# A change to a kernel

A Trainium2 kernel in raw Bass. Each change is traced through the code before it is run; then its result is given, and at the end why.

## The inputs

From the reference program:

~~~python
D_MODEL = 1024
BATCH = 1
SEQ = 256
DEPTH = 2
A_HEADS = 16
A_KV_HEADS = 4
A_HEAD_DIM = 64
A_REP = A_HEADS // A_KV_HEADS
IDX_HEADS = 8
IDX_DIM = 64
IDX_TOPK_MAX = 256
Q_BLOCK = 128
A_Q = A_HEADS * A_HEAD_DIM
A_KV = A_KV_HEADS * A_HEAD_DIM
A_IN = A_Q + 2 * A_KV + IDX_HEADS * IDX_DIM + IDX_DIM + IDX_HEADS
A_SPLITS = (A_Q, A_Q + A_KV, A_Q + 2 * A_KV, A_Q + 2 * A_KV + IDX_HEADS * IDX_DIM,
            A_Q + 2 * A_KV + IDX_HEADS * IDX_DIM + IDX_DIM)
B_HEADS = 4
B_DK = D_MODEL // 2 // B_HEADS
B_DV = D_MODEL // B_HEADS
B_GATE_RANK = 16
B_GATE_TAU = 16.0
B_CHUNK = 64
B_QK = B_HEADS * B_DK
B_V = B_HEADS * B_DV
B_IN = 2 * B_QK + 2 * B_V + B_GATE_RANK
B_SPLITS = (B_QK, 2 * B_QK, 2 * B_QK + B_V, 2 * B_QK + 2 * B_V)
D_FF = 4 * D_MODEL
ROPE_THETA = 500000.0
ROT_DIM = A_HEAD_DIM // 4
LN_EPS = 1e-5
RMS_EPS = 1e-6
DN_ALPHA = (2 * DEPTH) ** 0.25
DN_BETA = (8 * DEPTH) ** -0.25
N_A_LAYERS = (DEPTH + 1) // 2
N_B_LAYERS = DEPTH // 2
DEPTH_2 = 1
def setup_inputs(seed=0):
    out = dict(first_inputs(seed))
    for name, value in second_inputs(seed + 1).items():
        if name != "x":
            out[name + "_2"] = value
    return out
def setup_inputs(seed=0):
    import zlib
    import numpy as np
    out = dict(_drawn_inputs(seed))
    spreads = {}
    factors = {'b_b_a': 4.426,
     'b_g_norm': 8.0,
     'b_fgt_2': 32.856,
     'lam_q1_2': 4.431,
     'lam_k1_2': 3.186,
     'lam_k2_2': 2.822,
     'diff_norm_2': 2.768,
     'b_glu_2': 7.302,
     'conv_dw_b_2': 3.971,
     'conv_ln_g_2': 2.797,
     'conv_ln_b_2': 8.0,
     'b_gate_2': 8.0,
     'ffn_dw_b_2': 3.892}
    for name, (base, spread) in spreads.items():
        noise = np.random.default_rng([zlib.crc32(name.encode()), seed]).standard_normal(out[name].shape)
        drawn = base * np.exp(spread * noise) if base else spread * noise
        out[name] = __import__('jax').numpy.asarray(drawn.astype(out[name].dtype))
    for name, factor in factors.items():
        out[name] = (out[name] * factor).astype(out[name].dtype)
    return out
~~~

## The kernel

This version passes the check below. Parts that the changes do not touch are left out, as marked.

~~~python
import numpy as np
import concourse.bass as bass
from concourse import mybir
from concourse.alu_op_type import AluOpType as ALU
from contextlib import ExitStack
P = 128
S = 256
D = 1024
DB = D // P
RING = 4
UT = 16
UW = UT * P
# ... lines 13 to 45 left out
def plan():
    job, last, n = {}, {}, [0]
    def add(name, i=0, unit=None, banks=1):
        job[name, i] = n[0]
        n[0] += banks
        if unit:
            last[U0[unit] + i] = n[0] - 1
    def units(name, count, banks=1):
        for i in range(count):
            add(name, i, name, banks)
    def norm(name, mean=False):
        if mean:
            add(name + "_mean")
        add(name + "_sq"); add(name + "_rstd")
    units("iq", 2); add("ik"); add("iw"); add("rope", 0); add("rope", 1); add("rope", 2)
    units("k", 1); units("v", 1); add("rope", 3)
# ... lines 62 to 69 stand in the diff
            units(f"up{layer}{half}", 8); units(f"dn{layer}{half}", 8)
        norm(f"ln{2 * layer + 1}", True)
        if layer == 0:
            units("gq", 2); units("gk", 2); add("alow"); add("gate_a", 0); add("gate_a", 1)
            units("gv", 4)
            for l in range(7):
# ... lines 76 to 102 left out
JOB, LAST = plan()
# ... lines 104 to 141 left out
def build(nc, units_d, x_d, mem_d, pos_d, vec_d, const_d, narrow_a_d, narrow_b_d, narrow_f_d, w_a2_d, b_fgt_d, lam_d, out_d):
# ... lines 143 to 146 left out
    with ctx:
        def sem(name):
            return ctx.enter_context(nc.semaphore(name))
        def sbuf(name, shape, dt=f32, where=ctx):
            return where.enter_context(nc.sbuf_tensor(name, shape, dt))
# ... lines 152 to 169 left out
        ident, ones = const("ident"), const("ones", 0, P)
        lg = [sbuf(f"lg{i}", [P, 2, S]) for i in range(2)]
        pr = [sbuf(f"pr{i}", [P, 2, S]) for i in range(2)]
        pT = [sbuf(f"pT{i}", [P, 4, P]) for i in range(2)]
        nmax = sbuf("nmax", [P, 2, 2])
        rsum = sbuf("rsum", [P, 2, 2])
        rinv = sbuf("rinv", [P, 2])
        squares_of = pr + lg
        def stage(*tensors):
# ... lines 179 to 189 stand in the diff
            ("sqr0", [P, 2, S]), ("sqr1", [P, 2, S]))
        relu, sqr = [relu0, relu1], [sqr0, sqr1]
        narrow_b, w_a2, alow, gqT, gkT, gv_tok, rgate, gtmp, bcum, decay, qk, attnT, state1, state2 = stage(
            ("narrow_b", [P, DB, 16]), ("w_a2", [16, 512]), ("alow", [16, S]), ("gqT", [P, 4, S]), ("gkT", [P, 4, S]),
            ("gv_tok", [P, 2, D]), ("rgate", [P, 8, S]), ("gtmp", [P, 4, S]), ("bcum", [P, 4, S]), ("decay", [P, 4, S]),
            ("qk", [P, 8, S]), ("attnT", [P, 8, 64]), ("state1", [P, 4, S]), ("state2", [P, 4, S]))
        attnD = z[:, 4:8, :].rearrange("p a (b s) -> p (a b) s", s=P)
        state = [bcum, state1, state2]
        (narrow_f, aqT, gate, fqT, fkT, fv_tok, upad, conv, scpad, sgate, mtmp0, mtmp1, bhi, blo, lamv, lamt, fgt, fc,
         bfg) = stage(
            ("narrow_f", [P, DB, 8]), ("aqT", [P, 4, S]), ("gate", [P, 8, S]), ("fqT", [P, 4, S]), ("fkT", [P, 4, S]),
# ... lines 201 to 207 left out
        memT, xkT, xv_tok, xqT = stage(
            ("memT", [P, DB, S]), ("xkT", [P, 4, S]), ("xv_tok", [P, 2, 512]), ("xqT", [P, 4, S]))
        gh, gl, fpad0, fpad1, fconv, fth, fy = stage(
# ... lines 211 to 213 left out
        lin = [ctx.enter_context(nc.psum_tensor(f"lin{i}", [P, 2, S], f32)) for i in range(RING)]
        att = [ctx.enter_context(nc.psum_tensor(f"att{i}", [P, 512], f32)) for i in range(4)]
        raw_full = [sem(f"raw_full{i}") for i in range(RING)]
        hi_ready = sem("hi_ready")
        lo_ready = sem("lo_ready")
        job_done = sem("job_done")
        evac = [sem(f"evac{i}") for i in range(RING)]
        x_loaded, consts_loaded, vec_loaded = sem("x_loaded"), sem("consts_loaded"), sem("vec_loaded")
        pos_loaded, narrow_a_loaded, gla_loaded = sem("pos_loaded"), sem("narrow_a_loaded"), sem("gla_loaded")
        mix_loaded, mem_loaded, out_stored = sem("mix_loaded"), sem("mem_loaded"), sem("out_stored")
        split_hi, split_lo = sem("split_hi"), sem("split_lo")
        reduced, trig = sem("reduced"), sem("trig")
        roped, kswapped = sem("roped"), sem("kswapped")
# ... lines 227 to 232 stand in the diff
        softplus = sem("softplus")
        gr_tanh, lvl_arg, lvl_exp, lvl_qk, attn_acc = sem("gr_tanh"), sem("lvl_arg"), sem("lvl_exp"), sem("lvl_qk"), sem("attn_acc")
        state_psum, state_ready = sem("state_psum"), sem("state_ready")
        kd_ready, q_decayed, gla_squared, gla_y = sem("kd_ready"), sem("q_decayed"), sem("gla_squared"), sem("gla_y")
        fg_soft, fc_ready = sem("fg_soft"), sem("fc_ready")
        lam_dot, lam_exp = sem("lam_dot"), sem("lam_exp")
        ya_squared, b_y, b_hi, b_lo = sem("ya_squared"), sem("b_y"), sem("b_hi"), sem("b_lo")
        mixed, conv_done, conv_normed, conv_tanh = sem("mixed"), sem("conv_done"), sem("conv_normed"), sem("conv_tanh")
        ff_conv, ff_tanh, ff_y, ff_hi, ff_lo = sem("ff_conv"), sem("ff_tanh"), sem("ff_y"), sem("ff_hi"), sem("ff_lo")
        dve_step, act_step = sem("dve_step"), sem("act_step")
# ... lines 243 to 248 left out
        SPLIT = counts([(e, 4) for e in ("x", "ao", "mlp0", "gla", "go", "mlp1", "mix", "out", "mem", "xq")] + [("xo", 2), ("ffn", 4)])
# ... lines 250 to 264 left out
        def evacuated(eng, j, g=None):
            eng.wait_ge(evac[j % RING], per(j // RING + 1, g, 1))
        def filled(eng, j, g=None):
            eng.wait_ge(job_done, per(j + 1, g, RING))
        class Chain:
            def __init__(self, eng, s):
                self.eng, self.sem, self.n, self.g, self.step = eng, s, 0, None, 0
            def link(self, ins):
                ins.then_inc(self.sem, 1)
                self.n += 1
                self.eng.wait_ge(self.sem, per(self.n, self.g, self.step))
            def enter(self, g, step):
                self.g, self.step, self.first = g, step, self.n
# ... lines 278 to 286 stand in the diff
        def att_blocks(u):
# ... lines 288 to 300 stand in the diff
        def free_after(u, kinds):
            return u - 1 if u and UNITS_ATT[u][0] in kinds and UNITS_ATT[u - 1][0] in kinds else u
        block = ctx.enter_context(nc.Block())
        @block.sync
        def _(sp):
            def load(u):
# ... lines 307 to 320 left out
        def _(pe):
            mm = nc.tensor.matmul
            def bank(j, g=None):
                if j >= RING:
                    evacuated(pe, j - RING, g)
                return lin[j % RING]
# ... lines 327 to 334 left out
            def unit_up(u, j, g=None):
# ... lines 336 to 340 left out
                last.then_inc(job_done, 1)
            def unit_first(u, j, event, g=None):
# ... lines 343 to 349 left out
                last.then_inc(job_done, 1)
            def unit_down(u, j, first, g=None):
# ... lines 352 to 357 left out
                last.then_inc(job_done, 1)
            def unit_tok(u, j):
                arrived(u)
                o = bank(j)
                for t in range(2):
                    for k in range(DB):
                        at = slice(t * P, (t + 1) * P)
                        last = three(o[:, t, :], (xh[:, k, at], xl[:, k, at]), tile(u, 2 * k, 2), k == 0, k == DB - 1)
                last.then_inc(job_done, 1)
            def unit_wide(u, j, a):
                arrived(u)
                for b in range(2):
# ... lines 370 to 373 left out
                    last.then_inc(job_done, 1)
# ... lines 375 to 391 left out
            def square_sum(name, blocks=DB):
                o = bank(JOB[name + "_sq", 0])
                for c in range(blocks // 2):
                    added = c in PAIRS.get(name, ())
                    if added:
                        pe.wait_ge(paired, PAIRED[name] + PAIRS[name].index(c) + 1)
# ... lines 398 to 401 left out
                last.then_inc(job_done, 1)
            def spread(name, i=0, heads=1):
                pe.wait_ge(inv_ready, INV[name] + 1)
                o = bank(JOB[name + "_rstd", i])
                for n in range(heads):
                    for t in range(2):
                        col = 2 * (i * heads + n) + t
                        last = mm(o[:, n, t * P:(t + 1) * P], inv[:, col:col + 1].broadcast_to([P, P]), ident, start=True, stop=True)
                last.then_inc(job_done, 1)
# ... lines 411 to 414 left out
                spread(name)
                keep_warm(11)
            def layer_norm(name):
                keep_warm(5)
                pe.wait_ge(z_summed, SUMMED[name] + DB)
                mm(bank(JOB[name + "_mean", 0])[:, 0, :], ones, zsum[:], start=True, stop=True).then_inc(job_done, 1)
# ... lines 421 to 438 stand in the diff
                        mm(o, fqT[r, i // 2, q], fkT[r, i // 2, 0:w], start=True, stop=False)
                        last = mm(o, ident[0:8, i:i + 1].broadcast_to([8, P]), fc[:, 0:w], start=False, stop=True)
                    else:
                        last = mm(o, xqT[:, i, q], xkT[:, i, :], start=True, stop=True)
                last.then_inc(lg_ready, 1)
            def att_transpose(u):
                pe.wait_ge(p_ready, u + 1)
                if u:
                    pe.wait_ge(pT_sb, u)
                for n, (m, b) in enumerate(att_blocks(u)):
                    last = nc.tensor.transpose(att[2][:, n * P:(n + 1) * P], pr[u % 2][:, m, b * P:(b + 1) * P], ident)
                last.then_inc(pT_psum, 1)
# ... lines 451 to 463 stand in the diff
                    last = mm(o, v, pT[u % 2][:, n, :], start=b == 0, stop=b == att_keys(u, m) // P - 1)
                last.then_inc(pv_psum, 1)
            def att_step(s, u0, n):
                if s < n:
                    att_logits(u0 + s)
                if 2 <= s < n + 2:
# ... lines 470 to 475 stand in the diff
            o = bank(JOB["ik", 0])
            for k in range(DB):
                last = mm(o[:, 0, :], narrow_a[:, k, 0:P], h[:, k, :], start=k == 0, stop=k == DB - 1)
            last.then_inc(job_done, 1)
            o = bank(JOB["iw", 0])
            for t in range(2):
                for k in range(DB):
                    last = mm(o[:, t, 0:8], h[:, k, t * P:(t + 1) * P], narrow_a[:, k, P:P + 8], start=k == 0, stop=k == DB - 1)
            last.then_inc(job_done, 1)
            def rope(r, raw_jobs, src):
                for j in raw_jobs:
                    evacuated(pe, j)
                o = bank(JOB["rope", r])
                n = src.shape[1]
                mm(o[:, 0:n, :], const("perm"), src, start=True, stop=True).then_inc(job_done, 1)
            rope(0, [JOB["iq", 0]], iqT[:, 0:2, :])
            rope(1, [JOB["iq", 1]], iqT[:, 2:4, :])
            rope(2, [JOB["ik", 0]], ikT[:])
            ups("k")
            unit_tok(U0["v"], JOB["v", 0])
            rope(3, [JOB["k", 0]], kT[:])
            pe.wait_ge(roped, 3)
            for i in range(6):
                o = bank(JOB["idx", i])
                t, heads = (0, range(i, 8, 2)) if i < 2 else (1, [(0, 2), (4, 6), (1, 3), (5, 7)][i - 2])
                w = P * (t + 1)
                for n, hd in enumerate(heads):
                    r = slice(64 * (hd % 2), 64 * (hd % 2) + 64)
# ... lines 504 to 515 stand in the diff
            def mlp(layer):
                for half in range(2):
                    up, dn = f"up{layer}{half}", f"dn{layer}{half}"
                    with pe.Fori(0, 2) as g:
                        for i in range(RING):
                            if half == i == 0:
# ... lines 522 to 533 left out
            o = bank(JOB["alow", 0])
            for k in range(DB):
                last = mm(o[0:16, 0, :], narrow_b[:, k, :], h[:, k, :], start=k == 0, stop=k == DB - 1)
            last.then_inc(job_done, 1)
            evacuated(pe, JOB["alow", 0])
            for i in range(2):
# ... lines 540 to 543 left out
                last.then_inc(job_done, 1)
            for i in range(4):
                unit_tok(U0["gv"] + i, JOB["gv", i])
            def level(l):
# ... lines 548 to 550 left out
                for hd in range(4):
                    for c in range(4):
                        at = slice(c * 64, c * 64 + 64)
                        both = qk[:, 4 * (l % 2) + hd, at]
                        keys, queries = (both, both) if l < 6 else (gkT[:, hd, at], gqT[:, hd, at])
                        last = mm(o[64 * (c % 2):64 * (c % 2) + 64, hd * 2 + c // 2, :], keys, queries, start=True, stop=True)
                last.then_inc(job_done, 1)
# ... lines 558 to 564 left out
            for t in range(2):
# ... lines 566 to 568 left out
                last.then_inc(job_done, 1)
# ... lines 570 to 577 left out
            for c in range(3):
                t, r = c // 2, slice(64 * (c % 2), 64 * (c % 2) + 64)
                for i in range(2):
# ... lines 581 to 584 left out
                    last.then_inc(state_psum if c else job_done, 1)
            for t in range(2):
                for i in range(2):
# ... lines 588 to 592 left out
                    for n in range(2):
                        hd = 2 * i + n
                        for dv in range(2):
                            at = slice(hd * S + dv * P, hd * S + dv * P + P)
# ... lines 597 to 600 left out
                    last.then_inc(job_done, 1)
# ... lines 602 to 607 left out
            last.then_inc(job_done, 1)
# ... lines 609 to 621 left out
            last.then_inc(job_done, 1)
# ... lines 623 to 640 left out
            for i in range(1, 4):
                unit_up(U0["gate0"] + i, JOB["gate0", i])
                att_step(10 + i, ATT0["D"], 16)
                if i == 1:
# ... lines 645 to 648 left out
                    last.then_inc(job_done, 1)
# ... lines 650 to 664 left out
            for i in range(4):
                unit_up(U0["gate1"] + i, JOB["gate1", i])
                if i == 1:
# ... lines 668 to 671 left out
                    last.then_inc(job_done, 1)
# ... lines 673 to 712 left out
            banks = [bank(JOB["xo", 0] + b) for b in range(2)]
            for c in range(2):
                have("xo", c + 1)
                for b in range(2):
# ... lines 717 to 719 left out
                    if c:
                        last.then_inc(job_done, 1)
# ... lines 722 to 729 left out
            for n in range(DB * FB):
# ... lines 731 to 738 left out
                if k == FB - 1:
                    last.then_inc(job_done, 1)
            norm("post_ffn", 0)
        @block.scalar
        def _(act):
# ... lines 744 to 746 left out
            def two(t, c):
                return t[:, 2 * c:2 * c + 2, :]
            def high_part(u, g=None, used=None):
# ... lines 750 to 752 left out
                if u >= RING:
                    act.wait_ge(job_done, per(LAST[u - RING] + 1 if used is None else used, g, RING))
                f(whi[u % RING][:], raw[u % RING][:], ACT.Copy).then_inc(hi_ready, 1)
# ... lines 756 to 761 left out
            def copy(name, i, dst, scale=1.0):
                unit(name, i)
                j = JOB[name, i]
                f(dst, lin[j % RING][:], ACT.Copy, scale=scale).then_inc(evac[j % RING], 1)
            def split(event, src, ready, n=4):
                for c in range(n):
                    ready(c)
                    f(two(xh, c), two(src, c), ACT.Copy).then_inc(split_hi, 1)
# ... lines 770 to 778 left out
            def deviation(name, over, eps, n=2):
# ... lines 780 to 785 left out
                f(dev[:, 0:n], sums, ACT.Sqrt, scale=1.0 / over, bias=eps).then_inc(evac[j % RING], 1)
# ... lines 787 to 801 left out
            def att_exp(u):
                act.wait_ge(neg_ready, u + 1)
                if u >= 2:
                    act.wait_ge(pT_psum, u - 1)
                for m in range(2):
                    w = att_keys(u, m)
                    last = f(pr[u % 2][:, m, 0:w], lg[u % 2][:, m, 0:w], ACT.Exp, scale=-1.0, bias=nmax[:, u % 2, m:m + 1],
                             accum_out=rsum[:, u % 2, m:m + 1])
                last.then_inc(exp_done, 1)
            def att_transposed(u):
# ... lines 812 to 815 left out
                f(pT[u % 2][:, 0:n, :], att[2][:, 0:n * P].rearrange("p (n q) -> p n q", q=P), ACT.Copy).then_inc(pT_sb, 1)
            def att_result(u):
                act.wait_ge(pv_psum, u + 1)
                n = 1 if UNITS_ATT[u][0] == "D" else 2
                f(att_out(u), att[3][att_rows(u), 0:n * P], ACT.Copy).then_inc(o_done, 1)
            def att_step(s, u0, n):
                if 2 <= s < n + 2:
                    att_transposed(u0 + s - 2)
                if s < n:
                    att_exp(u0 + s)
                if 3 <= s < n + 3:
                    att_result(u0 + s - 3)
# ... lines 828 to 832 left out
            split("x", h, lambda c: act.wait_ge(x_loaded, 16))
# ... lines 834 to 843 left out
            filled(act, j)
            f(ikT[:, 0, :], lin[j % RING][:, 0, :], ACT.Copy).then_inc(evac[j % RING], 1)
            copy("k", 0, kT[:])
            copy("v", 0, v_tok[:])
            for i in range(6):
                j = JOB["idx", i]
                filled(act, j)
                if i >= 2:
                    act.wait_ge(idx_acc, i - 1)
# ... lines 853 to 861 stand in the diff
                for half in range(2):
                    up, dn = f"up{layer}{half}", f"dn{layer}{half}"
                    base = 8 * (2 * layer + half)
                    with act.Fori(0, 2) as g:
                        for i in range(RING):
                            j = JOB[up, i]
                            high_part(U0[up] + i + AHEAD, g, j)
                            filled(act, j, g)
                            f(relu[i % 2][:], lin[j % RING][:], ACT.Relu).then_inc(evac[j % RING], 1)
                            act.wait_ge(sqr_done, per(base + i + 1, g, RING))
                            f(fh[:, bass.ds(g * 8 + 2 * i, 2), :], sqr[i % 2][:], ACT.Copy).then_inc(fhi, 1)
# ... lines 873 to 885 left out
            f(alow[:], lin[j % RING][0:16, 0, :], ACT.Copy).then_inc(evac[j % RING], 1)
# ... lines 887 to 890 left out
            f(decay[:], decay[:], ACT.Ln, bias=one).then_inc(softplus, 1)
            def gla_fill(name, i):
                unit(name, i)
                f(two(rgate, i), lin[JOB[name, i] % RING][:], ACT.Tanh, scale=0.5).then_inc(gr_tanh, 1)
            def level_decay(l):
                act.wait_ge(lvl_arg, l + 1)
                f(decay[:], gtmp[:], ACT.Exp, scale=1.0 / 16).then_inc(lvl_exp, 1)
# ... lines 898 to 907 left out
            f(decay[:], bcum[:], ACT.Exp, scale=1.0 / 16).then_inc(lvl_exp, 1)
            f(gtmp[:], gtmp[:], ACT.Exp, scale=-1.0 / 16).then_inc(lvl_exp, 1)
# ... lines 910 to 912 left out
            for t in range(2):
                j = JOB["kd", t]
                filled(act, j)
                f(kd_tok[:, t, :], lin[j % RING][:].rearrange("p a s -> p (a s)"), ACT.Copy).then_inc(evac[j % RING], 1)
            for t in range(2):
                for i in range(2):
                    j = JOB["gla_o", 2 * t + i]
                    filled(act, j)
                    f(qk[:, 4 * i:4 * i + 4, t * P:(t + 1) * P], lin[j % RING][:].rearrange("p a (b s) -> p (a b) s", s=P), ACT.Copy).then_inc(evac[j % RING], 1)
# ... lines 922 to 929 left out
            split("go", qk, lambda c: evacuated(act, JOB["gla_rstd", c // 2]) if c % 2 else act.wait_ge(gla_y, c // 2 + 1))
# ... lines 931 to 944 left out
            f(fc[:], fc[:], ACT.Ln, bias=one[0:8, :]).then_inc(fg_soft, 1)
            act.wait_ge(lam_dot, 2)
            f(lamt[:, 2:4], lamt[:, 0:2], ACT.Exp).then_inc(lam_exp, 1)
# ... lines 948 to 956 left out
            def branch_split(n, src, ready):
                for c in range(2):
                    ready(c)
                    f(two(bhi, c), two(src, c), ACT.Copy).then_inc(b_hi, 1)
# ... lines 961 to 967 left out
            for s in range(10):
                if s < 4:
                    unit("c", s)
                    j = JOB["c", s]
                    if s % 2 == 0:
                        if s:
                            evacuated(act, JOB["c", s - 1])
                        for m in range(2):
                            last = f(mtmp[0][:, m, :], lin[j % RING][:, m, :], ACT.Tanh, scale=0.5, bias=hvec[:, 36 + s + m:37 + s + m])
                        last.then_inc(evac[j % RING], 1)
                else:
# ... lines 979 to 981 left out
                    if i % 3 == 0:
                        if i:
                            evacuated(act, JOB["s", i - 2])
                        f(mtmp[1][:], lin[j % RING][:], ACT.Copy).then_inc(evac[j % RING], 1)
                    elif i % 3 == 2:
                        f(two(sgate, i // 3), lin[j % RING][:], ACT.Copy).then_inc(evac[j % RING], 1)
                att_step(s, ATT0["D"], 16)
            att_step(10, ATT0["D"], 16)
            gates(0, 0)
            act.wait_ge(o_done, 24)
            for i in range(2):
                f(two(z, i), two(aqT, i), ACT.Square).then_inc(ya_squared, 1)
            for i in range(1, 4):
                if i == 3:
                    branch_split(0, aqT, lambda c: evacuated(act, JOB["ya_rstd", c]))
                gates(0, i)
                att_step(10 + i, ATT0["D"], 16)
                if i == 1:
                    deviation("ya", P, eps_rms, 8)
            for i in range(2):
                high_part(U0["br0"] + i + AHEAD)
                att_step(14 + i, ATT0["D"], 16)
            for i in range(4):
# ... lines 1005 to 1007 left out
                if i == 0:
                    branch_split(1, sgate, lambda c: act.wait_ge(b_y, c + 1))
                att_step(16 + i, ATT0["D"], 16)
            passed("br3")
            for i in range(4):
                if i < 2:
                    act.wait_ge(mixed, 4 + 2 * i + 2)
                gates(1, i)
                if i == 0:
                    branch_split(2, fqT, lambda c: act.wait_ge(o_done, 32))
                elif i == 1:
                    squares("conv", conv, is_centered("conv", 2), 2)
                elif i == 2:
                    deviation("conv", 512, eps_rms)
            for i in range(2):
                act.wait_ge(conv_normed, i + 1)
                if i == 0:
                    act.wait_ge(mixed, 8)
                f(mtmp[i][:], two(conv, i), ACT.Tanh, scale=0.5).then_inc(conv_tanh, 1)
            passed("br1")
            for i in range(4):
# ... lines 1029 to 1031 left out
                if i == 0:
                    branch_split(3, conv, lambda c: act.wait_ge(b_y, 2 + c + 1))
            passed("br2")
            split("out", z, lambda c: act.wait_ge(mixed, 12 + c + 1))
            act.dma_start(memT[:], mem_d).then_inc(mem_loaded, 16)
            for i in range(4):
                if i == 2:
                    deviation("mem", D, eps_rms)
# ... lines 1040 to 1057 left out
            split("xo", xqT, lambda c: act.wait_ge(o_done, ATT0["X"] + 2 * c + 2), 2)
            passed("xo")
            for c in range(4):
                j = JOB["xo", 0] + c
                filled(act, j)
                f(two(z, c), lin[j % RING][:], ACT.Copy).then_inc(evac[j % RING], 1)
# ... lines 1064 to 1069 left out
            for s in range(FB + 2):
                if s < FB:
# ... lines 1072 to 1076 left out
                    f(fpad[u % 2][:, :, 2:], lin[j % RING][:], ACT.Copy).then_inc(evac[j % RING], 1)
                if 1 <= s < FB + 1:
# ... lines 1079 to 1082 left out
                    f(fth[:, u % 2, :], fconv[:, u % 2, 0, :], ACT.Tanh, scale=0.5).then_inc(ff_tanh, 1)
                if s >= 2:
                    u = s - 2
                    act.wait_ge(ff_y, u + 1)
                    f(gh[:, u, :], fy[:, u % 2, :], ACT.Copy).then_inc(ff_hi, 1)
# ... lines 1088 to 1092 left out
        def _(dve):
# ... lines 1094 to 1096 left out
            def two(t, c):
                return t[:, 2 * c:2 * c + 2, :]
# ... lines 1099 to 1103 left out
            def read_out(ins, j):
                ins.then_inc(evac[j % RING], 1)
# ... lines 1106 to 1115 left out
            def inverse(name, n=2):
# ... lines 1117 to 1121 left out
                v.reciprocal(inv[:, 0:n], dev[:, 0:n]).then_inc(inv_ready, 1)
            def center(name, t, width, n=4):
                j = JOB[name + "_mean", 0]
                p = psum(j)
                for c in range(n):
                    ins = v.scalar_tensor_tensor(out=two(t, c), in0=over(p[:, 0, :]), scalar=-1.0 / width, in1=two(t, c), op0=ALU.mult, op1=ALU.add)
# ... lines 1128 to 1134 left out
            def scale(name, c, src, dst, g_name, i=0):
                j = JOB[name + "_rstd", 0]
                p = psum(j)
                for m in (2 * c, 2 * c + 1):
                    ins = v.scalar_tensor_tensor(out=dst[:, m, :], in0=src[:, m, :], scalar=vcol(g_name, i + m), in1=p[:, 0, :], op0=ALU.mult, op1=ALU.mult)
# ... lines 1140 to 1143 left out
            def layer_norm(name, layer, event, g_name, b_name):
                def bias(m):
                    return vcol(b_name, DB * layer + m)
                def low_biased(c):
                    dve.wait_ge(split_hi, SPLIT[event] + c + 1)
                    for m in (2 * c, 2 * c + 1):
                        ins = v.scalar_tensor_tensor(out=xl[:, m, :], in0=z[:, m, :], scalar=bias(m), in1=xh[:, m, :].bitcast(f32), op0=ALU.add, op1=ALU.subtract)
# ... lines 1151 to 1175 left out
            def rms_residual(name, g_name):
# ... lines 1177 to 1179 left out
                for c in range(4):
                    for m in (2 * c, 2 * c + 1):
                        ins = v.scalar_tensor_tensor(out=z[:, m, :], in0=z[:, m, :], scalar=vcol(g_name, m), in1=p[:, 0, :], op0=ALU.mult, op1=ALU.mult)
# ... lines 1183 to 1185 left out
                        elif m % 2:
# ... lines 1187 to 1192 left out
            def residual(name, norm):
                for i in range(4):
                    low_part(U0[name] + i + AHEAD)
                    j = JOB[name, i]
                    read_out(v.scalar_tensor_tensor(out=two(z, i), in0=two(h, i), scalar=ALPHA, in1=psum(j)[:], op0=ALU.mult, op1=ALU.add), j)
                    evacuated(dve, j)
                    for m in (2 * i, 2 * i + 1):
                        add_up(m, SUMMED[norm] + m + 1)
            def att_neg(u):
                k, i, t = UNITS_ATT[u]
                dve.wait_ge(lg_ready, u + 1)
                if u >= 2:
# ... lines 1205 to 1213 stand in the diff
                    last = v.tensor_tensor_reduce(out=lg[u % 2][:, m, 0:w], in0=att_scores(u, m), in1=mask, scale=-(128 if k == "X" else 64) ** -0.5,
                                                  scalar=3.0e38, op0=ALU.add, op1=ALU.min, accum_out=nmax[:, u % 2, m:m + 1])
                last.then_inc(neg_ready, 1)
            def att_scale(u):
                dve.wait_ge(exp_done, u + 1)
                if u:
                    dve.wait_ge(p_ready, u)
                link(v.reciprocal(rinv[:], rsum[:, u % 2, :]))
                p0, p1 = [pr[u % 2][:, m, 0:att_keys(u, m)] for m in range(2)]
                if UNITS_ATT[u][0] == "D":
# ... lines 1224 to 1230 left out
            def att_step(s, u0, n):
                if s < n:
                    att_neg(u0 + s)
                if 1 <= s < n + 1:
                    att_scale(u0 + s - 1)
# ... lines 1236 to 1261 left out
            def rope(r, dst):
                j = JOB["rope", r]
                n = dst.shape[1]
                p = psum(j)
                read_out(v.tensor_tensor(rtmp[:, 0:n, :], p[:, 0:n, :], over(sinT, n), ALU.mult), j)
                link(v.tensor_tensor(dst, dst, over(cosT, n), ALU.mult))
                evacuated(dve, j)
                v.tensor_tensor(dst, dst, rtmp[:, 0:n, :], ALU.add).then_inc(roped, 1)
                dve.wait_ge(roped, r + 1)
# ... lines 1271 to 1278 left out
            v.tensor_copy(kswap[0:64, :, :], kT[64:128, :, :]).then_inc(kswapped, 1)
            v.tensor_copy(kswap[64:128, :, :], kT[0:64, :, :]).then_inc(kswapped, 1)
            for i in range(6):
# ... lines 1282 to 1284 left out
                for n, hd in enumerate(heads):
                    first = i in (0, 2) and n == 0
                    ins = v.scalar_tensor_tensor(out=work[:, t, 0:w], in0=rbuf[i % 2][:, n * w:(n + 1) * w], scalar=iw[:, t, hd:hd + 1],
# ... lines 1288 to 1293 left out
            for t in range(2):
                w = P * (t + 1)
                for _ in range(TOPK // 8):
                    link(v.max(top8[:], work[:, t, 0:w]))
                    link(v.match_replace(work[:, t, 0:w], top8[:], work[:, t, 0:w], TAKEN))
                link(v.tensor_scalar(selbias[:, t, 0:w], work[:, t, 0:w], TAKEN, NEG, ALU.not_equal, ALU.mult))
# ... lines 1300 to 1311 stand in the diff
            layer_norm("ln0", 0, "mlp0", "ln_mix_g", "ln_mix_b")
            def mlp(layer):
                for half in range(2):
                    up, dn = f"up{layer}{half}", f"dn{layer}{half}"
                    base = 8 * (2 * layer + half)
                    with dve.Fori(0, 2) as g:
                        for i in range(RING):
# ... lines 1319 to 1322 left out
                            at = bass.ds(g * 8 + 2 * i, 2)
                            v.tensor_tensor(fl[:, at, :], sqr[i % 2][:], fh[:, at, :].bitcast(f32), ALU.subtract).then_inc(flo, 1)
                    with dve.Fori(0, 2) as g:
                        for i in range(RING):
# ... lines 1327 to 1330 left out
                            if half == 0:
                                ins = v.scalar_tensor_tensor(out=z[:, m, :], in0=h[:, m, :], scalar=ALPHA, in1=p[:, 0:1, :], op0=ALU.mult, op1=ALU.add)
                            else:
                                ins = v.tensor_tensor(z[:, m, :], z[:, m, :], p[:, 0:1, :], ALU.add)
# ... lines 1335 to 1367 left out
            def level_pairs(l):
# ... lines 1369 to 1372 left out
                for side, src in ((0, gkT), (1, gqT)):
                    part = [t.rearrange("p a (n two w) -> p (a n) two w", two=2, w=half)[:, :, side, :] for t in (qk[:, 4 * (l % 2):4 * (l % 2) + 4, :], src[:], decay[:])]
                    ins = v.tensor_tensor(part[0], part[1], part[2], ALU.mult)
                ins.then_inc(lvl_qk, 1)
            def level_sum(l):
                j = JOB["level", l]
                p = psum(j)[:].rearrange("p a (b s) -> p (a b) s", s=64)
                mask = const("level", 64 * l, 64 * l + 64)[:, None, :].broadcast_to([P, 8, 64])
# ... lines 1381 to 1430 left out
            for c in (1, 2):
                for i in range(2):
# ... lines 1433 to 1435 left out
                    for n in range(2):
                        hd = 2 * i + n
                        ins = v.scalar_tensor_tensor(out=state[c][:, hd, :], in0=state[c - 1][:, hd, :], scalar=decay[:, hd, c * 64 + 63:c * 64 + 64],
                                                     in1=att[2 * c - 2 + i][:, n * S:(n + 1) * S], op0=ALU.mult, op1=ALU.add)
                    ins.then_inc(state_ready, 1)
            def gated(hd):
                evacuated(dve, JOB["gla_o", hd // 2])
                evacuated(dve, JOB["gla_o", 2 + hd // 2])
                for dv in range(2):
                    m = 2 * hd + dv
                    ins = v.scalar_tensor_tensor(out=rgate[:, m, :], in0=rgate[:, m, :], scalar=vcol("b_g_norm", dv), in1=qk[:, m, :], op0=ALU.mult, op1=ALU.mult)
# ... lines 1447 to 1455 left out
            for hd in range(4):
                j = JOB["gla_rstd", hd // 2]
                p = psum(j)
                if hd % 2:
                    ins = v.scalar_tensor_tensor(out=two(qk, hd), in0=two(rgate, hd), scalar=0.5, in1=over(p[:, 1, :]), op0=ALU.mult, op1=ALU.mult)
                    read_out(ins, j)
                else:
                    ins = v.scalar_tensor_tensor(out=two(qk, hd), in0=two(rgate, hd), scalar=0.5, in1=over(p[:, 0, :]), op0=ALU.mult, op1=ALU.mult)
# ... lines 1464 to 1472 left out
            for i in range(2):
                v.tensor_tensor_reduce(out=pr[0][:, i, 0:64], in0=lamv[:, 2 * i, :], in1=lamv[:, 2 * i + 1, :], scale=1.0, scalar=0.0,
                                       op0=ALU.mult, op1=ALU.add, accum_out=lamt[:, i:i + 1]).then_inc(lam_dot, 1)
# ... lines 1476 to 1483 left out
            link(v.tensor_tensor_scan(out=fc[:], data0=const("ones")[0:8, :], data1=fgt[:], initial=0.0, op0=ALU.mult, op1=ALU.add))
# ... lines 1485 to 1490 left out
            def conv_taps(n0, n1):
                for n in range(n0, min(n1, 4 * CONV_K)):
# ... lines 1493 to 1496 left out
                    else:
                        ins = v.scalar_tensor_tensor(out=conv[:, b, :], in0=x, scalar=w, in1=conv[:, b, :], op0=ALU.mult, op1=ALU.add)
# ... lines 1499 to 1516 left out
            def branch_sum(n, b, i, event=None):
                for c in (2 * i, 2 * i + 1):
# ... lines 1519 to 1524 left out
                    else:
                        ins = v.scalar_tensor_tensor(out=two(z, c), in0=t[:], scalar=0.5, in1=two(z, c), op0=ALU.mult, op1=ALU.add)
# ... lines 1527 to 1531 left out
            for s in range(10):
                next_low(*(("c", s) if s < 4 else ("s", s - 4)))
                if s < 4 and s % 2:
# ... lines 1535 to 1538 left out
                    for m in range(2):
                        b = s - 1 + m
                        ins = v.scalar_tensor_tensor(out=upad[:, b, CPAD:], in0=p[:, m, :], scalar=vcol("b_glu_2", b), in1=mtmp[0][:, m, :], op0=ALU.add, op1=ALU.mult)
# ... lines 1542 to 1557 left out
            for i in range(1, 4):
# ... lines 1559 to 1562 left out
                elif i == 3:
                    for c in range(2):
                        j = JOB["ya_rstd", c]
                        p = psum(j)
                        for n in range(2):
                            hd = 2 * c + n
                            ins = v.scalar_tensor_tensor(out=aqT[:, hd, :], in0=aqT[:, hd, :], scalar=hvec[:, 40:41], in1=p[:, n, :], op0=ALU.mult, op1=ALU.mult)
# ... lines 1570 to 1598 left out
            for b in range(4):
                ins = v.scalar_tensor_tensor(out=conv[:, b, :], in0=conv[:, b, :], scalar=vcol("conv_ln_g_2", b), in1=p[:, 0, :], op0=ALU.mult, op1=ALU.mult)
# ... lines 1601 to 1652 left out
            for s in range(FB + 2):
                if s < FB:
# ... lines 1655 to 1657 left out
                    for m in range(2):
# ... lines 1659 to 1661 left out
                        ins = v.scalar_tensor_tensor(out=acc, in0=x[:, 2:2 + S], scalar=vcol("ffn_dw_2", 4 * FB + b), in1=acc, op0=ALU.mult, op1=ALU.add)
# ... lines 1663 to 1757 left out
~~~

## The check

Each version is built for the chip and then run in the instruction-level simulator with its race detector on. The run must end, and the outputs must be finite and agree with the reference within bounds. A version can fail by a data race, a semaphore race, a deadlock, NaN or inf, wrong values, a read of memory that it has not written, or a refusal by the build. The simulator fills memory that was never written with NaN and refuses most reads of bytes that still belong to an earlier tile. The race detector takes semaphore waits and drains, with what follows from them, as order. Queue order serves between TensorE's matmuls and transposes, except in the row-tile case below; on another engine it does not order a compute instruction's write after an earlier compute instruction's read, whatever the distance. It also counts as data races, when nothing orders them, two engines on one PSUM bank and 32-partition quadrant, reads included; two matmuls from different row tiles of one tiling mode into one bank and quadrant; and two Pool instructions in which different Q7 cores both read or both write the same 16 partitions, the cores being counted from each operand's start partition. A wait on an engine's compute instruction covers its earlier compute instructions. Most reads of SBUF or PSUM bytes last written under another tensor's name are refused, padding included.

## Change 1, to the kernel above

~~~diff
--- before.py
+++ after.py
@@ -62,8 +62,11 @@
     for i in range(6):
         add("idx", i)
     units("q", 4)
-    for i in range(4):
-        add("rope", 4 + i)
+    add("rope", 4); add("rope", 5)
+    for p in range(8):
+        if p in (2, 4):
+            add("rope", 5 + p // 2)
+        add("scores", p, banks=2)
     units("ao", 4); norm("ln0", True)
     for layer in range(2):
         for half in range(2):
@@ -179,11 +182,13 @@
             with ExitStack() as own:
                 return [sbuf(t[0], t[1], t[2] if len(t) > 2 else f32, own) for t in tensors]
         (narrow_a, qT, kT, kswap, v_tok, iqT, ikT, cosT, sinT, ang, turns, posi, iw, work, selbias, rbuf0, rbuf1, rtmp,
-         top8) = stage(
+         top8, pT2, pT3, amax, asum) = stage(
             ("narrow_a", [P, DB, 136]), ("qT", [P, 8, S]), ("kT", [P, 2, S]), ("kswap", [P, 2, S]),
             ("v_tok", [P, 2, S]), ("iqT", [P, 4, S]), ("ikT", [P, 1, S]), ("cosT", [P, S]), ("sinT", [P, S]),
             ("ang", [P, S]), ("turns", [P, S]), ("posi", [P, S], i32), ("iw", [P, 2, 8]), ("work", [P, 2, S]),
-            ("selbias", [P, 2, S]), ("rbuf0", [P, 512]), ("rbuf1", [P, 512]), ("rtmp", [P, 2, S]), ("top8", [P, 8]))
+            ("selbias", [P, 2, S]), ("rbuf0", [P, 512]), ("rbuf1", [P, 512]), ("rtmp", [P, 2, S]), ("top8", [P, 8]),
+            ("pT2", [P, 4, P]), ("pT3", [P, 4, P]), ("amax", [P, 4, 2]), ("asum", [P, S]))
+        scores, apT = lg + pr, pT + [pT2, pT3]
         rbuf = [rbuf0, rbuf1]
         fh, fl, relu0, relu1, sqr0, sqr1 = stage(
             ("fh", [P, 16, S], f32r), ("fl", [P, 16, S], f32r), ("relu0", [P, 2, S]), ("relu1", [P, 2, S]),
@@ -227,6 +232,7 @@
         idx_acc = sem("idx_acc")
         lg_ready, neg_ready, exp_done, p_ready = sem("lg_ready"), sem("neg_ready"), sem("exp_done"), sem("p_ready")
         pT_psum, pT_sb, pv_psum, o_done = sem("pT_psum"), sem("pT_sb"), sem("pv_psum"), sem("o_done")
+        a_exp, a_pT_psum, a_pT_sb, a_pv_psum, a_done = sem("a_exp"), sem("a_pT_psum"), sem("a_pT_sb"), sem("a_pv_psum"), sem("a_done")
         z_summed, centered, squared, normed = sem("z_summed"), sem("centered"), sem("squared"), sem("normed")
         paired, scaled, inv_ready = sem("paired"), sem("scaled"), sem("inv_ready")
         sqr_done, fhi, flo = sem("sqr_done"), sem("fhi"), sem("flo")
@@ -278,9 +284,9 @@
             def leave(self, times):
                 assert self.n - self.first == self.step, (self.n - self.first, self.step)
                 self.n, self.g = self.first + times * self.step, None
-        UNITS_ATT = [("A", i, None) for i in range(16)] + [("D", j, t) for j in range(4) for t in range(2)] \
+        UNITS_ATT = [("D", j, t) for j in range(4) for t in range(2)] \
             + [("F", i, None) for i in range(8)] + [("X", j, None) for j in range(4)]
-        ATT0 = {k: [u[0] for u in UNITS_ATT].index(k) for k in "ADFX"}
+        ATT0 = {k: [u[0] for u in UNITS_ATT].index(k) for k in "DFX"}
         def att_keys(u, m):
             k, i, t = UNITS_ATT[u]
             return {"X": S, "D": P * ((t or 0) + 1)}.get(k, P * (m + 1))
@@ -288,13 +294,13 @@
             return [(m, b) for m in range(1 if UNITS_ATT[u][0] == "D" else 2) for b in range(att_keys(u, m) // P)]
         def att_rows(u):
             k, i, t = UNITS_ATT[u]
-            return slice(64 * (i % 2), 64 * (i % 2) + 64) if k in "AF" else slice(0, P)
+            return slice(64 * (i % 2), 64 * (i % 2) + 64) if k == "F" else slice(0, P)
         def att_cols(u):
             k, i, t = UNITS_ATT[u]
             return slice(P * t, P * t + P) if k == "D" else slice(0, S)
         def att_out(u):
             k, i, t = UNITS_ATT[u]
-            return {"A": qT, "D": aqT, "F": fqT, "X": xqT}[k][att_rows(u), i // 2 if k in "AF" else i, att_cols(u)]
+            return {"D": aqT, "F": fqT, "X": xqT}[k][att_rows(u), i // 2 if k == "F" else i, att_cols(u)]
         def att_scores(u, m):
             bank, at = (m, 0) if UNITS_ATT[u][0] == "D" else (u % 2, S * m)
             return att[bank][:, at:at + att_keys(u, m)]
@@ -421,18 +427,14 @@
                 norm(name)
             def att_logits(u):
                 k, i, t = UNITS_ATT[u]
-                if free_after(u, "AFX"):
-                    pe.wait_ge(neg_ready, free_after(u, "AFX"))
+                if free_after(u, "FX"):
+                    pe.wait_ge(neg_ready, free_after(u, "FX"))
                 for m in range(2):
                     o = att_scores(u, m)
                     w = att_keys(u, m)
                     q = slice((m if t is None else t) * P, (m if t is None else t) * P + P)
                     r = att_rows(u)
-                    if k == "A":
-                        pe.wait_ge(roped, 5 + i // 4)
-                        keys = kT if i // 4 % 2 == i % 2 else kswap
-                        last = mm(o, qT[r, i // 2, q], keys[r, i // 8, 0:w], start=True, stop=True)
-                    elif k == "D":
+                    if k == "D":
                         r = slice(64 * m, 64 * m + 64)
                         last = mm(o, aqT[r, i, q], akT[r, i, 0:w], start=True, stop=True)
                     elif k == "F":
@@ -451,13 +453,11 @@
             def att_values(u):
                 k, i, t = UNITS_ATT[u]
                 pe.wait_ge(pT_sb, u + 1)
-                if free_after(u, "AF"):
-                    pe.wait_ge(o_done, free_after(u, "AF"))
+                if free_after(u, "F"):
+                    pe.wait_ge(o_done, free_after(u, "F"))
                 for n, (m, b) in enumerate(att_blocks(u)):
                     o = att[3][att_rows(u), m * P:(m + 1) * P]
-                    if k == "A":
-                        v = v_tok[:, b, 64 * (i // 4):64 * (i // 4) + 64]
-                    elif k == "F":
+                    if k == "F":
                         v = fv_tok[:, b, 64 * i:64 * i + 64]
                     else:
                         v = (av_tok if k == "D" else xv_tok)[:, b, i * P:(i + 1) * P]
@@ -470,6 +470,38 @@
                     att_transpose(u0 + s - 2)
                 if 3 <= s < n + 3:
                     att_values(u0 + s - 3)
+            def pair_scores(p):
+                pe.wait_ge(roped, 5 + p // 2)
+                j = JOB["scores", p]
+                o = [bank(j + e) for e in range(2)]
+                for m in range(2):
+                    w, q = P * (m + 1), slice(m * P, m * P + P)
+                    for e in range(2):
+                        r = slice(64 * e, 64 * e + 64)
+                        keys = kT if p // 2 % 2 == e else kswap
+                        last = mm(o[e][:, m, 0:w], qT[r, p, q], keys[r, p // 4, 0:w], start=True, stop=True)
+                        if m:
+                            last.then_inc(job_done, 1)
+            def pair_transposes(p):
+                for e in range(2):
+                    pe.wait_ge(a_exp, 2 * p + e + 1)
+                    if p:
+                        pe.wait_ge(a_pT_sb, 2 * (p - 1) + e + 1)
+                    for n, (m, b) in enumerate(((0, 0), (1, 0), (1, 1))):
+                        last = nc.tensor.transpose(att[e][:, n * P:(n + 1) * P], scores[2 * (p % 2) + e][:, m, b * P:(b + 1) * P], ident)
+                    last.then_inc(a_pT_psum, 1)
+            def pair_values(p):
+                pe.wait_ge(a_pT_sb, 2 * p + 2)
+                if p >= 2:
+                    pe.wait_ge(a_done, p - 1)
+                o = att[2 + p % 2]
+                for b in range(2):
+                    q0, n = b * P, 2 - b
+                    for at, w in ((0, v_tok[:, b, 64 * (p // 2):64 * (p // 2) + 64]), (S, ones[:, 0:64])):
+                        for e in range(2):
+                            t = apT[2 * (p % 2) + e][:, 2 * b:2 * b + n, :]
+                            last = mm(o[64 * e:64 * e + 64, at + q0:at + S], w, t, start=b == at == 0, stop=b == 1 and at == S)
+                last.then_inc(a_pv_psum, 1)
             ups("iq", "x")
             pe.wait_ge(consts_loaded, 16)
             pe.wait_ge(narrow_a_loaded, 16)
@@ -504,12 +536,21 @@
                     last = mm(o[:].rearrange("p a s -> p (a s)")[:, n * w:(n + 1) * w], iqT[r, hd // 2, t * P:(t + 1) * P], ikT[r, 0, 0:w], start=True, stop=True)
                 last.then_inc(job_done, 1)
             ups("q")
-            for i in range(4):
+            for i in range(2):
                 rope(4 + i, [JOB["q", i]], qT[:, 2 * i:2 * i + 2, :])
             pe.wait_ge(kswapped, 2)
             evacuated(pe, JOB["v", 0])
-            for s in range(16 + 3):
-                att_step(s, ATT0["A"], 16)
+            for s in range(8 + 2):
+                if s in (2, 4):
+                    i = 1 + s // 2
+                    rope(4 + i, [JOB["q", i]], qT[:, 2 * i:2 * i + 2, :])
+                if s < 8:
+                    pair_scores(s)
+                if 2 <= s:
+                    pair_values(s - 2)
+                if 1 <= s < 9:
+                    pair_transposes(s - 1)
+            pe.wait_ge(a_pT_sb, 16)
             keep_warm(9)
             ups("ao", "ao")
             layer_norm("ln0")
@@ -853,9 +894,27 @@
                 f(rbuf[i % 2][:], lin[j % RING][:].rearrange("p a s -> p (a s)"), ACT.Relu, scale=64 ** -0.5).then_inc(evac[j % RING], 1)
             for i in range(4):
                 copy("q", i, two(qT, i))
-            for s in range(16 + 3):
-                att_step(s, ATT0["A"], 16)
-            split("ao", qT, lambda c: act.wait_ge(o_done, 4 * c + 4))
+            def pair_exp(p):
+                j = JOB["scores", p]
+                for e in range(2):
+                    evacuated(act, j + e)
+                    sc = scores[2 * (p % 2) + e]
+                    for m in range(2):
+                        w = P * (m + 1)
+                        last = f(sc[:, m, 0:w], sc[:, m, 0:w], ACT.Exp, scale=-1.0, bias=amax[:, 2 * (p % 2) + e, m:m + 1])
+                    last.then_inc(a_exp, 1)
+            def pair_transposed(p):
+                for e in range(2):
+                    act.wait_ge(a_pT_psum, 2 * p + e + 1)
+                    if p >= 2 and e == 0:
+                        act.wait_ge(a_pv_psum, p - 1)
+                    f(apT[2 * (p % 2) + e][:, 0:3, :], att[e][:, 0:3 * P].rearrange("p (n q) -> p n q", q=P), ACT.Copy).then_inc(a_pT_sb, 1)
+            for s in range(8 + 1):
+                if s < 8:
+                    pair_exp(s)
+                if s:
+                    pair_transposed(s - 1)
+            split("ao", qT, lambda c: act.wait_ge(a_done, 2 * c + 2))
             passed("ao")
             layer_norm("ln0", "mlp0", lambda m: vcol("ln_mix_b", m))
             def mlp(layer):
@@ -1205,9 +1264,7 @@
                     dve.wait_ge(exp_done, u - 1)
                 for m in range(2):
                     w = att_keys(u, m)
-                    if k == "A":
-                        mask = selbias[:, m, 0:w]
-                    elif k == "X":
+                    if k == "X":
                         mask = const("zero").broadcast_to([P, S])
                     else:
                         mask = const("chunk" if k == "D" else "causal", P * (1 - (m if t is None else t)), S)
@@ -1300,12 +1357,33 @@
                 link(v.tensor_tensor(selbias[:, t, 0:w], selbias[:, t, 0:w], const("causal", P * (1 - t), S), ALU.add))
                 next_low("q", t + 1)
             rope(4, two(qT, 0))
-            for s in range(16 + 1):
-                att_step(s, ATT0["A"], 16)
-                if s < 3:
-                    rope(5 + s, two(qT, 1 + s))
+            def pair_neg(p):
+                j = JOB["scores", p]
+                for e in range(2):
+                    filled(dve, j + e)
+                    if p >= 2:
+                        dve.wait_ge(a_pT_psum, 2 * (p - 2) + e + 1)
+                    for m in range(2):
+                        w = P * (m + 1)
+                        last = v.tensor_tensor_reduce(out=scores[2 * (p % 2) + e][:, m, 0:w], in0=lin[(j + e) % RING][:, m, 0:w], in1=selbias[:, m, 0:w],
+                                                      scale=-64 ** -0.5, scalar=3.0e38, op0=ALU.add, op1=ALU.min, accum_out=amax[:, 2 * (p % 2) + e, m:m + 1])
+                    read_out(last, j + e)
+            def pair_result(p):
+                dve.wait_ge(a_pv_psum, p + 1)
+                if p:
+                    dve.wait_ge(a_done, p)
+                o = att[2 + p % 2]
+                link(v.reciprocal(asum[:], o[:, S:2 * S]))
+                v.tensor_tensor(qT[:, p, :], o[:, 0:S], asum[:], ALU.mult).then_inc(a_done, 1)
+            for s in range(8 + 2):
+                if s < 8:
+                    pair_neg(s)
+                if s in (0, 2, 4):
+                    rope(5 + s // 2, two(qT, 1 + s // 2))
                 if s == 3:
                     next_low("q", 3)
+                if s >= 2:
+                    pair_result(s - 2)
             for c in range(4):
                 low("ao", qT, c)
             residual("ao", "ln0")
~~~

### Trace

1. Hunks in order, without judgement.
- `plan()`: ropes 4 and 5 come first, then `scores` 0 to 7 at two banks each, with rope 6 before scores 2 and rope 7 before scores 4.
- First `stage`: adds `pT2`, `pT3`, `amax`, `asum`; makes `scores = lg + pr` and `apT = pT + [pT2, pT3]`.
- Semaphores: `a_exp`, `a_pT_psum`, `a_pT_sb`, `a_pv_psum`, `a_done`.
- `UNITS_ATT`, `ATT0`, `att_rows`, `att_out`: the 16 A units are removed.
- PE `att_logits`, `att_values`: A branches dropped. New `pair_scores`, `pair_transposes`, `pair_values`; new loop; a wait on `a_pT_sb` 16 before `keep_warm(9)`.
- ACT: `pair_exp`, `pair_transposed`; `split("ao")` waits on `a_done`.
- DVE: A mask dropped; `pair_neg`, `pair_result`; ropes 5 to 7 at s = 0, 2, 4.

2. Job numbers. Let rope 4 be J. Then rope 5 is J+1, scores 0 J+2..3, scores 1 J+4..5, rope 6 J+6, scores 2 J+7..8, scores 3 J+9..10, rope 7 J+11, scores 4 J+12..13, and scores 7 ends at J+19. PE issues rope 6 at s = 2 (`i = 1 + s // 2` = 2) and rope 7 at s = 4, both before that trip's scores, so `job_done` rises in plan order. In `pair_scores` only the m = 1 matmuls increment, e = 0 then e = 1, matching j and j+1.

3. Can the ring stall here? At s = 1, bank J+5 needs the evacuation of J+1; DVE does `pair_neg(0)` and then `rope(5)`, and neither needs scores 1. At s = 2, rope 6 needs J+2, and scores 2 needs J+3 and J+4, with `pair_neg(1)` freeing J+4. At s = 3, J+10 needs J+6, which DVE's `rope(6)` frees after `pair_neg(2)`. At s = 5, J+15 needs J+11, and `rope(7)` follows `pair_neg(4)`. The `roped` waits 5, 6, 7, 8 for pairs 0, 2, 4, 6 are met by ropes 4, 5, 6, 7. No cycle.

4. Is a score buffer reused too early? `pair_neg(2)`, e = 0, waits `a_pT_psum` 1, the transposes of pair 0. Those waited on `a_exp` 1, so ACT's reads of the scores and of `amax` are covered. For pair 7, e = 1 the wait is 12, which is pair 5, e = 1. PE reaches transposes of pair 5 at s = 6, before it needs anything from `pair_neg(7)`. Closed.

5. PSUM banks. `att[e]` is rewritten after `a_pT_sb >= 2 * (p - 1) + e + 1`, once ACT's copy is done. `att[2 + p % 2]` is rewritten after `a_done >= p - 1`; at p = 2 that is 1, after `pair_result(0)`. The two row tiles of `pair_scores` write different banks `o[0]` and `o[1]`. The two halves of `pair_values` contract over all 128 rows and write partitions 0 to 63 and 64 to 127, so they are column tiles, not different row tiles.

6. Do the written-bits spoil `pair_values`? `start=b==at==0` holds for the first matmul of each e only. By the Trainium skill's PSUM page, a starting matmul clears the bits of its whole 2 KiB bank on the quadrants written, so e = 0 clears quadrants 0 and 1 and e = 1 clears 2 and 3. The sum columns from 256 then find clear bits and are overwritten. For b = 1, columns 128 to 255 and 384 to 511 have set bits and accumulate. The block lists give `apT` slots 0, 1 for key block 0 and slot 2 for key block 1, as used. Correct.

7. Values and operands. Heads 2p and 2p+1 use KV head `p // 2`, key rows `keys[r, p // 4]`, and `kT` where `p // 2 % 2 == e`; these equal the old `i // 4`, `i // 8`, `i // 4 % 2 == i % 2`. `pair_result` gives each DVE instruction one PSUM operand; the reciprocal is followed by `link`, and `asum` reuse is covered by `dve.wait_ge(a_done, p)`. `apT` reuse waits on `a_pv_psum >= p - 1`. The A phase therefore ends with `a_done` = 8, which satisfies `2 * c + 2` for c = 3.

8. Space. The first stage sums to 39,264 bytes per partition before and 44,416 after. The GLA stage already takes 512 + 2048 + 1024 + 2×4096 + 2×8192 + 3×4096 + 8192 + 2048 + 8192 = 58,880, so the stage peak does not grow. `sqr1` (38,912 to 40,959) now overlaps `pT2`. DVE writes it in `mlp`, after `pair_result(7)` waited on `a_pv_psum` 8, which covers the last `pT2` read. Closed.

9. What hung on the removed A units? `o_done` is incremented in one printed place, ACT's `att_result`: `f(att_out(u), ...).then_inc(o_done, 1)`, once per unit of `UNITS_ATT`. Formerly units 0 to 15 were A, 16 to 23 D, 24 to 31 F and 32 to 35 X. Now D is 0 to 7, F 8 to 15 and X 16 to 19. `ATT0["D"]` is 0, so `att_neg`, `att_logits` and the other per-unit waits (`u + 1`) follow. `o_done` thus reaches 8 after D and at most 20 in the whole run. Do any waits carry literal counts?

10. On ACT, after `att_step(10, ATT0["D"], 16)` and `gates(0, 0)`, stands `act.wait_ge(o_done, 24)`. No hunk touches it: the ACT hunk ends near `layer_norm("ln0", "mlp0", ...)`, and the next hunk is already in DVE's `att_neg`. The old meaning was 16 A + 8 D = 24. Now what is the count there? In `att_step(s, u0, n)`, `att_result(u0 + s - 3)` runs for s from 3; trips s = 3 to 10 give units 0 to 7, so `o_done` is 8 when every D result is done.

11. Could anything else raise it to 24? The remaining F results are issued by ACT itself, in the `att_step(10 + i, ...)` calls behind this wait. The new A path increments `a_done`, not `o_done`. Even all 20 units would leave it below 24. A count of `a_done` (8) cannot help, being another semaphore. So ACT waits for ever at 24, with `o_done` at 8.

12. The same fault appears again in `branch_split(2, fqT, lambda c: act.wait_ge(o_done, 32))`: old 16 + 8 + 8, now 16 at that point. The wait in `split("xo", ...)` uses `ATT0["X"] + 2 * c + 2` and shifts correctly. DVE's and PE's own literal counts, if any, lie in lines left out.

13. Could a fault come earlier? The D phase starts with `att_logits(0)` without a `neg_ready` wait; the A phase's own uses of `att[0]` and `att[1]` were drained before `a_pT_sb` 16, on which PE waited. `keep_warm`'s bank is left out. Nothing printed in the new A phase failed in steps 3 to 8.

14. Weighing. The pair attention itself traces through. The stale absolute count `act.wait_ge(o_done, 24)` is certain on every schedule, since the producer can never reach it; the stale 32 lies behind it. The forecast is a hang in the D/F attention: ACT stops, and PE and DVE then starve on its evacuations and exponentials.

Verdict before the run: it deadlocks (chance of passing: 3 in 100).

### Result

The version deadlocked.

~~~text
DeadlockException: Deadlock detected!
simulate(): machine quiescent with 8 timeline(s) still parked — deadlock:
  Core 0: ACT waits for an instruction of its own.
  The program has branches, so an instruction said to be still to come may never run.
  Core 0: ACT is stuck at I-9958 (Activation, kernel.py:1052): o_done (Sem134) is 8 and must be >= 24. ACT I-9974 (Activation, kernel.py:861) would add 1, but comes 11 instructions after this wait, on the same engine; 11 more instructions would add to it.
  Core 0: PL is stuck at I-13665 (EventSemaphore): barrier_Pool_Activation_PE_DVE_SP_gather (Sem96) is 0 and must be >= 4. ACT I-13656 (Drain, just after kernel.py:827) would add 1, but comes 425 instructions after I-9958, where ACT is stuck; 3 more instructions would add to it.
  Core 0: SP is stuck at I-294 (DMACopy, kernel.py:315): lo_ready (Sem105) is 118 and must be >= 119. DVE I-12526 (TensorTensor, kernel.py:1168) would add 1, but DVE is stuck at it; 64 more instructions would add to it.
  Core 0: PE is stuck at I-5805 (EventSemaphore, just before kernel.py:395): ya_squared (Sem166) is 0 and must be >= 2. ACT I-9958 (Activation, kernel.py:1052) would add 1, but ACT is stuck at it; 1 more instruction would add to it.
  Core 0: DVE is stuck at I-12526 (TensorTensor, kernel.py:1168): hi_ready (Sem104) is 118 and must be >= 119. ACT I-9962 (Activation, kernel.py:796) would add 1, but comes 3 instructions after I-9958, where ACT is stuck; 64 more instruct
~~~

## Trying a fix

Steps 9 to 12 found it: ACT's `act.wait_ge(o_done, 24)` counts 16 removed A units, and the message shows `o_done` at 8. The repair takes both counts from `ATT0`: `ATT0["F"]` (8) there, and `ATT0["X"]` (16) in place of the stale 32 in `branch_split(2, ...)`.

~~~diff
--- before.py
+++ after.py
@@ -1048,5 +1048,5 @@
             att_step(10, ATT0["D"], 16)
             gates(0, 0)
-            act.wait_ge(o_done, 24)
+            act.wait_ge(o_done, ATT0["F"])
             for i in range(2):
                 f(two(z, i), two(aqT, i), ACT.Square).then_inc(ya_squared, 1)
@@ -1074,5 +1074,5 @@
                 gates(1, i)
                 if i == 0:
-                    branch_split(2, fqT, lambda c: act.wait_ge(o_done, 32))
+                    branch_split(2, fqT, lambda c: act.wait_ge(o_done, ATT0["X"]))
                 elif i == 1:
                     squares("conv", conv, is_centered("conv", 2), 2)
~~~

The first wait is met at 8, once ACT has issued `att_result` for all D units; the second is met at 16, after `att_step(19, ...)` has finished the F units. Both still cover every result that the next reads need, and no space or semaphore changes. The X waits already follow `ATT0`. The remaining risk is another stale count in a left-out PE or DVE line, or a race or wrong value that the hang hid. A pass is likely. Chance of passing: 82 in 100.

The patched version passed the check.

The run confirms both thresholds together on this schedule; neither hunk was tested alone, and the patched version was not run on a chip. The patch cures the fault and gives up no overlap and no part of the change. The forecast for the fix is off in "after `att_step(19, ...)` has finished the F units": `att_result` runs only for `3 <= s < n + 3`, so `att_step(18, ...)` issues the last F result.

## Why change 1 failed

The deciding rule comes from the code: a wait for at least a count is met only if the increments that do not themselves depend on this wait can reach that count. Here the engine that waits is also the one that counts, so only the increments it issues before the wait can serve. Before the change the 16 A results, issued earlier on ACT, made up the difference and kept both literals true. A chip would hang too (not run); the Trainium skill's page on debugging hangs lists unsatisfiable semaphore waits as a cause.

The trace in hindsight. The verdict before the run was right, and steps 9 and 10, with the total of 20 in step 11, decided it.

Step 14 is false in "PE and DVE then starve on its evacuations and exponentials": PE is parked on `ya_squared` and DVE on `hi_ready`. Step 11 is also too narrow where it puts the F results in the `att_step(10 + i, ...)` calls: those issue units 8 to 10, and the `att_step(14 + i, ...)` and `att_step(16 + i, ...)` calls issue units 11 to 15. All of them stand behind the wait, so the verdict is not touched.

The stale 32 of step 12 is real by the code, though no run stopped at it, and the patched version has it repaired. Step 13 leaves `keep_warm`'s bank open because its lines are left out, and step 8 takes DVE as the writer of `sqr1` from left-out lines. The failing run got through the A phase and the D results; the patched version ran to the end with outputs within bounds, so the new A path holds under the check.

To carry over. When units are removed from a list whose completions feed a running semaphore, find every wait on that semaphore, also outside the diff, and recount each literal threshold against the results that the reads behind it need and the count that can be reached at that point, not only against the new total; waits written relative to the list's start index move by themselves.
